# Reordering the seven block products of a gate/up unit in the FFN, on the tensor engine and in the scalar engine's PSUM copies

A Trainium2 kernel in raw Bass, reviewed for correctness before it was run.

## The reference

~~~python
import math
import jax
import jax.numpy as jnp
from jax import lax
import numpy as np
D_MODEL = 1024
BATCH = 1
SEQ = 256
DEPTH = 2
DEC_BATCH = 8
DEC_SEQ = 1
PAST_LEN = 2048
PAGE_SIZE = 128
RWKV_HEADS = 8
RWKV_HEAD_DIM = 64
RWKV_WIDTH = RWKV_HEADS * RWKV_HEAD_DIM
DECAY_LORA = 64
ICLR_LORA = 64
GATE_LORA = 128
GN_EPS = 64e-5
MLA_HEADS = 8
QK_NOPE_DIM = 64
QK_ROPE_DIM = 32
V_HEAD_DIM = 64
MLA_WIDTH = MLA_HEADS * V_HEAD_DIM
Q_LORA = 256
KV_LORA = 128
ROPE_THETA = 10000.0
MLA_SCALE = (QK_NOPE_DIM + QK_ROPE_DIM) ** -0.5
Q_BLOCK = 128
RWKV_PROJ = 3 * RWKV_WIDTH + DECAY_LORA + ICLR_LORA + GATE_LORA
MLA_PROJ = Q_LORA + KV_LORA + QK_ROPE_DIM
IN_PROJ = RWKV_PROJ + MLA_PROJ
MIX_WIDTH = RWKV_WIDTH + MLA_WIDTH
N_MEM = 256
MEM_HEADS = 4
MEM_HEAD_DIM = D_MODEL // MEM_HEADS
D_FF = 2816
RMS_EPS = 1e-6
kernel_name = 'hymba_rwkv7_mla_macaron_step'
def rmsnorm(x, g):
    xf = x.astype(jnp.float32)
    y = xf * lax.rsqrt(jnp.mean(xf * xf, axis=-1, keepdims=True) + RMS_EPS)
    return (y * g.astype(jnp.float32)).astype(x.dtype)
def swiglu_ffn(h, w_gate, w_up, w_down):
    return (jax.nn.silu(h @ w_gate) * (h @ w_up)) @ w_down
def rope(x, pos):
    half = QK_ROPE_DIM // 2
    inv_freq = ROPE_THETA ** (-jnp.arange(half, dtype=jnp.float32) / half)
    ang = pos.astype(jnp.float32)[:, None] * inv_freq[None, :]
    ang = ang.reshape((ang.shape[0],) + (1,) * (x.ndim - 3) + (half,))
    cos, sin = jnp.cos(ang), jnp.sin(ang)
    xf = x.astype(jnp.float32)
    x1, x2 = xf[..., :half], xf[..., half:]
    return jnp.concatenate([x1 * cos - x2 * sin, x1 * sin + x2 * cos], axis=-1).astype(x.dtype)
def token_shift(p, prev, mu):
    p_prev = jnp.concatenate([prev[:, None, :].astype(p.dtype), p[:, :-1]], axis=1)
    return p + (p_prev - p) * mu, p[:, -1]
def rwkv7_mix(p, s0, w0, w_up, a0, a_up, g_up, k_k, k_a, r_k, gn_w, gn_b):
    B, T, _ = p.shape
    H, N, W = RWKV_HEADS, RWKV_HEAD_DIM, RWKV_WIDTH
    o1 = 3 * W
    r = p[..., :W]
    k = p[..., W:2 * W]
    v = p[..., 2 * W:o1]
    wd = p[..., o1:o1 + DECAY_LORA]
    ad = p[..., o1 + DECAY_LORA:o1 + DECAY_LORA + ICLR_LORA]
    gd = p[..., o1 + DECAY_LORA + ICLR_LORA:]
    w_log = -jax.nn.softplus(-(w0 + jnp.tanh(wd) @ w_up)) - 0.5
    decay = jnp.exp(-jnp.exp(w_log.astype(jnp.float32)))
    a = jax.nn.sigmoid(a0 + ad @ a_up)
    g = jax.nn.sigmoid(gd) @ g_up
    heads = lambda t: t.astype(jnp.float32).reshape(B, T, H, N)
    kk = heads(k * k_k)
    kk = kk / jnp.maximum(jnp.linalg.norm(kk, axis=-1, keepdims=True), 1e-12)
    k = k * (1.0 + (a - 1.0) * k_a)
    r_h, k_h, v_h, a_h, w_h = heads(r), heads(k), heads(v), heads(a), heads(decay)
    b_h = kk * a_h
    def step(S, inp):
        r_t, w_t, k_t, v_t, kk_t, b_t = inp
        S_kk = jnp.einsum('bhvk,bhk->bhv', S, kk_t)
        S = S * w_t[:, :, None, :] - S_kk[..., None] * b_t[:, :, None, :] + v_t[..., None] * k_t[:, :, None, :]
        return S, jnp.einsum('bhvk,bhk->bhv', S, r_t)
    seq_first = lambda t: jnp.swapaxes(t, 0, 1)
    xs = (seq_first(r_h), seq_first(w_h), seq_first(k_h), seq_first(v_h), seq_first(kk), seq_first(b_h))
    s_last, o = lax.scan(step, s0.astype(jnp.float32), xs)
    o = seq_first(o)
    mean = jnp.mean(o, axis=-1, keepdims=True)
    var = jnp.mean(jnp.square(o - mean), axis=-1, keepdims=True)
    o = ((o - mean) * lax.rsqrt(var + GN_EPS)).reshape(B, T, W) * gn_w + gn_b
    bonus = jnp.sum(r_h * k_h * r_k, axis=-1, keepdims=True) * v_h
    out = (o + bonus.reshape(B, T, W)) * g
    return out.astype(p.dtype), s_last.astype(s0.dtype)
def mla_project(pm, pos, q_norm, w_uq, kv_norm, w_uk):
    B, T, _ = pm.shape
    c_q = rmsnorm(pm[..., :Q_LORA], q_norm)
    c_kv = rmsnorm(pm[..., Q_LORA:Q_LORA + KV_LORA], kv_norm)
    k_rope = rope(pm[..., Q_LORA + KV_LORA:], pos)
    q = (c_q @ w_uq).reshape(B, T, MLA_HEADS, QK_NOPE_DIM + QK_ROPE_DIM)
    q_rope = rope(q[..., QK_NOPE_DIM:], pos)
    q_lat = jnp.einsum('bthd,chd->bthc', q[..., :QK_NOPE_DIM], w_uk)
    return q_lat, q_rope, c_kv, k_rope
def mla_scores(q_lat, q_rope, c_kv, k_rope):
    s = jnp.einsum('bqhc,bkc->bhqk', q_lat, c_kv) + jnp.einsum('bqhr,bkr->bhqk', q_rope, k_rope)
    return s.astype(jnp.float32) * MLA_SCALE
def mla_attend_prompt(q_lat, q_rope, c_kv, k_rope):
    B, T, H, C = q_lat.shape
    nb = T // Q_BLOCK
    blocks = lambda t: jnp.moveaxis(t.reshape((B, nb, Q_BLOCK) + t.shape[2:]), 1, 0)
    k_pos = jnp.arange(T)
    def one_block(args):
        i, ql, qr = args
        s = mla_scores(ql, qr, c_kv, k_rope)
        q_pos = i * Q_BLOCK + jnp.arange(Q_BLOCK)
        s = jnp.where(k_pos[None, :] <= q_pos[:, None], s, -jnp.inf)
        pr = jax.nn.softmax(s, axis=-1).astype(c_kv.dtype)
        return jnp.einsum('bhqk,bkc->bqhc', pr, c_kv)
    o = lax.map(one_block, (jnp.arange(nb), blocks(q_lat), blocks(q_rope)))
    return jnp.moveaxis(o, 0, 1).reshape(B, T, H, C)
def mla_attend_sample(q_lat, q_rope, c_new, kr_new, ckv_past, kr_past):
    T = q_lat.shape[1]
    P = ckv_past.shape[1]
    s_past = mla_scores(q_lat, q_rope, ckv_past, kr_past)
    causal = jnp.tril(jnp.ones((T, T), dtype=bool))
    s_new = jnp.where(causal, mla_scores(q_lat, q_rope, c_new, kr_new), -jnp.inf)
    pr = jax.nn.softmax(jnp.concatenate([s_past, s_new], axis=-1), axis=-1).astype(c_new.dtype)
    return (jnp.einsum('bhqk,bkc->bqhc', pr[..., :P], ckv_past)
            + jnp.einsum('bhqk,bkc->bqhc', pr[..., P:], c_new))
def memory_kv(mem, g, w_k, w_v):
    m = rmsnorm(mem, g)
    shp = (mem.shape[0], mem.shape[1], MEM_HEADS, MEM_HEAD_DIM)
    return (m @ w_k).reshape(shp), (m @ w_v).reshape(shp)
def memory_cross_attend(h, mem_k, mem_v, w_q, w_o):
    B, T, _ = h.shape
    q = (h @ w_q).reshape(B, T, MEM_HEADS, MEM_HEAD_DIM)
    s = jnp.einsum('bthd,bmhd->bhtm', q, mem_k).astype(jnp.float32) * (MEM_HEAD_DIM ** -0.5)
    pr = jax.nn.softmax(s, axis=-1).astype(mem_v.dtype)
    return jnp.einsum('bhtm,bmhd->bthd', pr, mem_v).reshape(B, T, D_MODEL) @ w_o
def setup_inputs(seed: int = 0) -> dict:
    key = jax.random.key(seed)
    ks = iter(jax.random.split(key, 64))
    def nrm(shape, scale=1.0):
        return jax.random.normal(next(ks), shape, jnp.float32) * scale
    def gain(shape):
        return 1.0 + nrm(shape, 0.02)
    L, D = DEPTH, D_MODEL
    n_pages = PAST_LEN // PAGE_SIZE
    n_phys = (DEC_BATCH * n_pages * 5) // 4
    page_table = jax.random.permutation(next(ks), n_phys)[:DEC_BATCH * n_pages]
    page_table = page_table.reshape(DEC_BATCH, n_pages).astype(jnp.int32)
    return {
        'x_prompt': nrm((BATCH, SEQ, D)),
        'x_sample': nrm((DEC_BATCH, DEC_SEQ, D)),
        'cache_ckv': nrm((L, n_phys, PAGE_SIZE, KV_LORA)),
        'cache_krope': nrm((L, n_phys, PAGE_SIZE, QK_ROPE_DIM)),
        'state_wkv': nrm((L, DEC_BATCH, RWKV_HEADS, RWKV_HEAD_DIM, RWKV_HEAD_DIM), 0.3),
        'state_shift': nrm((L, DEC_BATCH, RWKV_PROJ)),
        'cache_mem_k': nrm((L, DEC_BATCH, N_MEM, MEM_HEADS, MEM_HEAD_DIM)),
        'cache_mem_v': nrm((L, DEC_BATCH, N_MEM, MEM_HEADS, MEM_HEAD_DIM)),
        'page_table': page_table,
        'mem_prompt': nrm((BATCH, N_MEM, D)),
        'norm_ffn1': gain((L, D)),
        'ffn1_w_gate': nrm((L, D, D_FF), D ** -0.5),
        'ffn1_w_up': nrm((L, D, D_FF), D ** -0.5),
        'ffn1_w_down': nrm((L, D_FF, D), D_FF ** -0.5),
        'norm_mix': gain((L, D)),
        'w_in': nrm((L, D, IN_PROJ), D ** -0.5),
        'shift_mu': jax.random.uniform(next(ks), (L, RWKV_PROJ), jnp.float32, 0.1, 0.9),
        'rwkv_w0': nrm((L, RWKV_WIDTH), 0.5),
        'rwkv_w_up': nrm((L, DECAY_LORA, RWKV_WIDTH), 0.5 * DECAY_LORA ** -0.5),
        'rwkv_a0': nrm((L, RWKV_WIDTH), 0.5),
        'rwkv_a_up': nrm((L, ICLR_LORA, RWKV_WIDTH), 0.5 * ICLR_LORA ** -0.5),
        'rwkv_g_up': nrm((L, GATE_LORA, RWKV_WIDTH), 2.0 * GATE_LORA ** -0.5),
        'rwkv_k_k': 0.85 + nrm((L, RWKV_WIDTH), 0.05),
        'rwkv_k_a': 1.0 + nrm((L, RWKV_WIDTH), 0.05),
        'rwkv_r_k': nrm((L, RWKV_HEADS, RWKV_HEAD_DIM), 0.1),
        'rwkv_gn_w': gain((L, RWKV_WIDTH)),
        'rwkv_gn_b': nrm((L, RWKV_WIDTH), 0.02),
        'mla_q_norm': gain((L, Q_LORA)),
        'mla_w_uq': nrm((L, Q_LORA, MLA_HEADS * (QK_NOPE_DIM + QK_ROPE_DIM)), Q_LORA ** -0.5),
        'mla_kv_norm': gain((L, KV_LORA)),
        'mla_w_uk': nrm((L, KV_LORA, MLA_HEADS, QK_NOPE_DIM), KV_LORA ** -0.5),
        'mla_w_uv': nrm((L, KV_LORA, MLA_HEADS, V_HEAD_DIM), KV_LORA ** -0.5),
        'w_out': nrm((L, MIX_WIDTH, D), MIX_WIDTH ** -0.5),
        'norm_cross': gain((L, D)),
        'norm_mem': gain((L, D)),
        'mem_w_q': nrm((L, D, D), D ** -0.5),
        'mem_w_k': nrm((L, D, D), D ** -0.5),
        'mem_w_v': nrm((L, D, D), D ** -0.5),
        'mem_w_o': nrm((L, D, D), D ** -0.5),
        'norm_ffn2': gain((L, D)),
        'ffn2_w_gate': nrm((L, D, D_FF), D ** -0.5),
        'ffn2_w_up': nrm((L, D, D_FF), D ** -0.5),
        'ffn2_w_down': nrm((L, D_FF, D), D_FF ** -0.5),
        'norm_final': gain((D,)),
    }
def reference(x_prompt, x_sample, cache_ckv, cache_krope, state_wkv, state_shift, cache_mem_k, cache_mem_v,
              page_table, mem_prompt,
              norm_ffn1, ffn1_w_gate, ffn1_w_up, ffn1_w_down, norm_mix, w_in, shift_mu,
              rwkv_w0, rwkv_w_up, rwkv_a0, rwkv_a_up, rwkv_g_up, rwkv_k_k, rwkv_k_a, rwkv_r_k, rwkv_gn_w, rwkv_gn_b,
              mla_q_norm, mla_w_uq, mla_kv_norm, mla_w_uk, mla_w_uv, w_out,
              norm_cross, norm_mem, mem_w_q, mem_w_k, mem_w_v, mem_w_o,
              norm_ffn2, ffn2_w_gate, ffn2_w_up, ffn2_w_down, norm_final):
    def trunk(x, pos, shift0, wkv0, mem_k, mem_v, attend):
        B, T, _ = x.shape
        ckvs, krs, wkvs, shifts = [], [], [], []
        for l in range(DEPTH):
            h = rmsnorm(x, norm_ffn1[l])
            x = x + 0.5 * swiglu_ffn(h, ffn1_w_gate[l], ffn1_w_up[l], ffn1_w_down[l])
            h = rmsnorm(x, norm_mix[l])
            proj = h @ w_in[l]
            p_rwkv, shift_last = token_shift(proj[..., :RWKV_PROJ], shift0[l], shift_mu[l])
            o_rwkv, wkv_last = rwkv7_mix(p_rwkv, wkv0[l], rwkv_w0[l], rwkv_w_up[l], rwkv_a0[l], rwkv_a_up[l],
                                         rwkv_g_up[l], rwkv_k_k[l], rwkv_k_a[l], rwkv_r_k[l],
                                         rwkv_gn_w[l], rwkv_gn_b[l])
            q_lat, q_rope, c_kv, k_rope = mla_project(proj[..., RWKV_PROJ:], pos, mla_q_norm[l], mla_w_uq[l],
                                                      mla_kv_norm[l], mla_w_uk[l])
            o_lat = attend(l, q_lat, q_rope, c_kv, k_rope)
            o_mla = jnp.einsum('bthc,chd->bthd', o_lat, mla_w_uv[l]).reshape(B, T, MLA_WIDTH)
            x = x + jnp.concatenate([o_rwkv, o_mla], axis=-1) @ w_out[l]
            h = rmsnorm(x, norm_cross[l])
            x = x + memory_cross_attend(h, mem_k[l], mem_v[l], mem_w_q[l], mem_w_o[l])
            h = rmsnorm(x, norm_ffn2[l])
            x = x + 0.5 * swiglu_ffn(h, ffn2_w_gate[l], ffn2_w_up[l], ffn2_w_down[l])
            ckvs.append(c_kv)
            krs.append(k_rope)
            wkvs.append(wkv_last)
            shifts.append(shift_last)
        return rmsnorm(x, norm_final), jnp.stack(ckvs), jnp.stack(krs), jnp.stack(wkvs), jnp.stack(shifts)
    Bp, Tp, _ = x_prompt.shape
    mem_k_list, mem_v_list = [], []
    for l in range(DEPTH):
        mk, mv = memory_kv(mem_prompt, norm_mem[l], mem_w_k[l], mem_w_v[l])
        mem_k_list.append(mk)
        mem_v_list.append(mv)
    new_mem_k_prompt = jnp.stack(mem_k_list)
    new_mem_v_prompt = jnp.stack(mem_v_list)
    y_prompt, new_ckv_prompt, new_krope_prompt, new_wkv_prompt, new_shift_prompt = trunk(
        x_prompt, jnp.arange(Tp),
        jnp.zeros((DEPTH, Bp, RWKV_PROJ), x_prompt.dtype),
        jnp.zeros((DEPTH, Bp, RWKV_HEADS, RWKV_HEAD_DIM, RWKV_HEAD_DIM), state_wkv.dtype),
        new_mem_k_prompt, new_mem_v_prompt,
        lambda l, ql, qr, c, k: mla_attend_prompt(ql, qr, c, k))
    Bd, Td, _ = x_sample.shape
    past_len = page_table.shape[1] * PAGE_SIZE
    def attend_sample(l, ql, qr, c, k):
        ckv_past = cache_ckv[l, page_table].reshape(Bd, past_len, KV_LORA)
        kr_past = cache_krope[l, page_table].reshape(Bd, past_len, QK_ROPE_DIM)
        return mla_attend_sample(ql, qr, c, k, ckv_past, kr_past)
    y_sample, new_ckv_sample, new_krope_sample, new_wkv_sample, new_shift_sample = trunk(
        x_sample, past_len + jnp.arange(Td), state_shift, state_wkv, cache_mem_k, cache_mem_v, attend_sample)
    return (y_prompt, y_sample, new_ckv_prompt, new_krope_prompt, new_wkv_prompt, new_shift_prompt,
            new_mem_k_prompt, new_mem_v_prompt, new_ckv_sample, new_krope_sample, new_wkv_sample, new_shift_sample)
_drawn_inputs = setup_inputs
def setup_inputs(seed=0):
    import zlib
    import numpy as np
    out = dict(_drawn_inputs(seed))
    spreads = {}
    factors = {'cache_krope': 3.705,
     'norm_ffn1': 3.015,
     'rwkv_k_k': 3.164,
     'rwkv_gn_w': 2.78,
     'rwkv_gn_b': 2.702,
     'mla_q_norm': 8.0,
     'mla_kv_norm': 3.182,
     'norm_cross': 8.0,
     'norm_mem': 2.871,
     'norm_ffn2': 5.306,
     'norm_final': 2.772}
    for name, (base, spread) in spreads.items():
        noise = np.random.default_rng([zlib.crc32(name.encode()), seed]).standard_normal(out[name].shape)
        drawn = base * np.exp(spread * noise) if base else spread * noise
        out[name] = jnp.asarray(drawn.astype(out[name].dtype))
    for name, factor in factors.items():
        out[name] = (out[name] * factor).astype(out[name].dtype)
    return out
~~~

## The kernel before

This version passed the check below.

Parts that the change does not touch are left out, as marked.

~~~python
from contextlib import ExitStack
import numpy as np
import concourse.bass as bass
from concourse import mybir
ALU = mybir.AluOpType
ACT = mybir.ActivationFunctionType
AX = mybir.AxisListType
F32 = mybir.dt.float32
I32 = mybir.dt.int32
P = 128
DEPTH, D, SEQ, NS = 2, 1024, 256, 8
NT = SEQ + NS
KD = D // P
FF = 2816
KF = FF // P
HT = NT // 2
KH = KD // 2
PAIRS = KD // 2
PARTS = (4, 4, 3)
NU, NC3 = KF, 3 * PAIRS
H, HD = 8, 64
NJ = H // 2
RW = 14
NOPE, ROPE, CL = 64, 32, 128
QT = 2
PAST, PAGE = 2048, 128
JS = PAST // P
REC = 2 * CL + ROPE
SLOTS = 4
CHUNK = 64
LEVELS = 6
MH, MD, NM = 4, 256, 256
MLA_SCALE = (NOPE + ROPE) ** -0.5
MEM_SCALE = MD ** -0.5
RMS_EPS, GN_EPS = 1e-6, 64e-5
DECAY_C = float(np.exp(-0.5))
NEG = -1e30
VEC = {}
# ... lines 39 to 42 left out
NV = sum(t for _, t in VEC.values())
CON = {}
# ... lines 45 to 48 left out
NC_ = sum(t for _, t in CON.values())
SW = {}
# ... lines 51 to 53 left out
NSW = sum(t for _, t in SW.values())
C_IN, C_OUT, C_Q, C_MEMK, C_MEMV, C_O = 0, 9, 13, 17, 21, 25
C_BLOCKS = 29
C_SLOTS = 2
C_EARLY = C_OUT + 2
SP_PAGES = 16
RECORDS = 4
LAG = 0
NEAR = 12
FIRST = 1
GATE_BANKS = (1, 7, 5, 6)
MIXED = [12, 13, 4, 5, 6, 7, 0, 1, 2, 3, 8, 9, 10, 11]
EARLY = 3 * CHUNK
UNITS = [(0, 0, 4), (0, 4, 4)] + [(1, h, 2) for h in range(0, H, 2)]
# ... lines 68 to 94 left out
MILESTONES = {
# ... lines 96 to 104 left out
MILESTONE_OF = {name: shared for shared, names in MILESTONES.items() for name in names.split()}
# ... lines 106 to 126 left out
def build(nc, t, totals):
# ... lines 128 to 130 left out
    def signal(name):
# ... lines 132 to 135 left out
        if name not in signals:
            unit = 16 if "loaded" in name or "spread" in name or "stored" in name else 1
            signals[name] = Signal(name, ctx.enter_context(nc.semaphore(name)), totals.get(name, (0, 0)), where, unit)
        return signals[name]
    def sbuf(name, shape, dtype=F32):
        return ctx.enter_context(nc.sbuf_tensor(name, shape, dtype))
    with ctx:
        ctx.enter_context(nc.allow_non_contiguous_dma("small strided pieces"))
        bank = [ctx.enter_context(nc.psum_tensor(f"bank{i}", [P, 512], F32)) for i in range(8)]
# ... lines 145 to 160 left out
        ARENA = 25140
        arena = sbuf("arena", [P, ARENA])
        vec_dram = nc.dram_tensor("sample_vectors", (6, NS, H * HD), F32, kind="Internal").ap()
        out_dram = nc.dram_tensor("sample_outputs", (NS, H * HD), F32, kind="Internal").ap()
# ... lines 165 to 184 left out
        MIX = r.at
# ... lines 186 to 206 left out
        RECORDS_AT = r.at
# ... lines 208 to 235 left out
        AR = r.take(NJ, 2, SEQ)
# ... lines 237 to 240 left out
        MB = [r.take(2, NJ, 2, CHUNK) for _ in range(2)]
        MK = [r.take(2, NJ, 2, CHUNK) for _ in range(2)]
        Ml = [r.take(H, CHUNK) for _ in range(2)]
        X = [r.take(H, CHUNK) for _ in range(2)]
        XT = [r.take(H, CHUNK) for _ in range(2)]
        Y = [dinv.rearrange("p j t -> p (j t)")[:, 512 * T:512 * T + 512] for T in range(2)]
        U = [Kt.rearrange("p j t -> p (j t)")[:, 512 * T:512 * T + 512] for T in range(2)]
        G = [dex.rearrange("p j t -> p (j t)")[:, 512 * T:512 * T + 512] for T in range(2)]
        squared = p[:, 8:12, :].rearrange("p j t -> p (j t)")
        Zd = G[0]
        WT = [Ml[n // 2].rearrange("p m t -> p (m t)")[:, 256 * (n % 2):256 * (n % 2) + 256] for n in range(4)]
        Z = [None] + [a.rearrange("p m t -> p (m t)") for a in X]
# ... lines 253 to 261 left out
        S = r.take(32, HD)
# ... lines 263 to 291 left out
        KT = r.take(KD, NM)
        V = r.take(2, D)
# ... lines 294 to 308 left out
        scratch = sq[:, 3:KD, :].rearrange("p k n -> p (k n)")
        left = [scratch[:, 660 * u:660 * u + 2 * HT] for u in range(2)]
        right = [scratch[:, 660 * u + 2 * HT:660 * u + 660] for u in range(2)]
        first_product, crossed = scratch[:, 660:660 + HT], scratch[:, 660 + HT:660 + 3 * HT]
        def quarter(slot, i, j):
# ... lines 314 to 323 left out
        SCORE_BANKS = (4, 5, 0, 1)
# ... lines 325 to 465 left out
                    pool.dma_start(S, t["state_wkv"][layer].rearrange("b h (a v) k -> (b h a) v k", a=2)))
                wait_apart(pool, stored.at(3))
                def compact(T):
                    return MB[T].rearrange("p o j a t -> p (o j) a t")[:, :, 0, :]
                def mask(ap):
                    return ap.rearrange("p (o n) -> p o n", o=1).broadcast_to([P, H, CHUNK])
                def keep_level(T, n):
                    signal("level_ready").by(
                        nc.gpsimd.tensor_tensor(Ml[T], compact(T), mask(c("lvl", LEVELS)[:, n, :]), ALU.mult))
                wait_apart(pool, (signal("constants_loaded").sem, 16))
                for T in range(2):
                    wait_apart(pool, signal("mb_out").at(T + 1))
                    keep_level(T, 1)
                    chain(nc.gpsimd.tensor_tensor(XT[T], compact(T), mask(c("lvl", LEVELS)[:, 0, :]), ALU.mult))
                    chain(nc.gpsimd.tensor_tensor(XT[T], XT[T], mask(c("eye")), ALU.add), signal("xt_begun"))
                wait_apart(pool, signal("state_loaded").at(1))
                wait_apart(pool, signal("rkr_ready").at(1))
                signal("state_loaded").by(pool.dma_start(early_block, t["blocks"][layer, C_EARLY]))
                for n in range(2, LEVELS):
                    for T in range(2):
                        wait_apart(pool, signal("y_ready").at(2 * (n - 2) + T + 1))
                        keep_level(T, n)
                wait_apart(pool, signal("so_ready").at(1))
                signal("so_spread").by(
                    pool.dma_start(out_dram.rearrange("b (g v) -> (b g) v", v=32), so))
                wait_apart(pool, signal("so_spread").at(1))
                signal("so_loaded").by(pool.dma_start(so_tok[0:NS, :], out_dram))
                wait_apart(pool, signal("z_out").at(4))
                stored.by(pool.dma_start(t["o_wkv"][layer], Z[4].rearrange("p (j v) -> p j v", j=NJ)))
                wait_apart(pool, stored.at(4))
                def load_keys(b):
                    signal(f"mem_k_loaded{b}").by(
                        pool.dma_start(mem_slot(b), t["mem_k"][layer, b].rearrange("p a b -> p (a b)")))
                wait_apart(pool, signal("rwkv_ready").at(4))
                for b in range(4, NS):
                    load_keys(b)
                wait_apart(pool, signal("mix_ready").at(6))
                signal("mem_loaded").by(pool.dma_start(memg, t["mem"]))
                wait_apart(pool, signal("state_ready").at(1))
                stored.by(pool.dma_start(t["o_wkv_s"][layer], S.rearrange("p a b -> p (a b)")))
                wait_apart(pool, stored.at(5))
                for b in (2, 3):
                    load_keys(b)
                for b in range(NS):
                    wait_apart(pool, signal("mem_k_used").at(b + 1))
                    signal(f"mem_v_loaded{b}").by(
                        pool.dma_start(mem_slot(b), t["mem_v"][layer, b].rearrange("p a b -> p (a b)")))
                wait_apart(pool, signal("kt_out").at(KD))
                stored.by(pool.dma_start(t["o_mem_k"][layer], KT))
                wait_apart(pool, signal("v_out").at(8))
                stored.by(pool.dma_start(t["o_mem_v"][layer], V))
                wait_apart(pool, stored.at(7))
            use_register(pool)
            where["phase"] = "after"
            wait_apart(pool, signal("root_ready").at(1))
            for k in range(5, KD):
                signal("final_share").by(nc.gpsimd.tensor_tensor(hT[:, k, :], hT[:, k, :], rstd[:], ALU.mult))
        @block.tensor
        def _(pe):
            def sum_squares(into=6, memory=False):
                signal("sumsq_ready").by(mm(bank[into][:, 0:NT], ones[:], mem_squares if memory else squares))
            def sum_rows(into=6):
                for n, rows in enumerate((squares, sq[:, 0, :], sq[:, 1, :])):
                    last = mm(bank[into][:, 0:NT], ones[:], rows, n == 0, n == 2)
                signal("sumsq_ready").by(last)
            def keep_warm(times, n=7):
                for _ in range(times):
                    mm(bank[n][:, 0:NT], ones[:], con[:, 0:NT])
            def ffn(f):
                def multiply(out, weights, operands, start=True, stop=True, ready=None):
                    for k, rhs in enumerate(operands):
                        for name, at in (ready or {}).get(k, ()):
                            pe.wait_ge(*signal(name).at(at))
                        last = nc.tensor.matmul(out, tile_of(weights, k), rhs, start=start and k == 0,
                                                stop=stop and k == len(operands) - 1, skip_group_check=True)
                    return last
                def h_half(j, half):
                    return [halves(hT[:, KH * j + k, :])[half] for k in range(KH)]
                def h_sum(kind):
                    return [h_t[:, kind, k, :] for k in range(KH)]
                def unit(slot, u, n, loads, times=1):
                    a, c, bd = product[u]
                    w = unit_slots[slot]
                    s3, s2, s4 = (sums[u][:, kind, :] for kind in range(3))
                    at = NU * f + n + 1
                    def p1(ready=None):
                        pe.wait_ge(*signal(f"unit_loaded{slot}").at(loads))
                        signal("product1_ready").by(multiply(a[:, 0:HT], quarter(w, 0, 0), h_half(0, 0), ready=ready), times)
                    def p5(ready=None):
                        pe.wait_ge(*signal("unit_sums_begun").at(at - 1))
                        signal("product2_ready").by(multiply(c[:, 0:HT], quarter(w, 1, 0), h_sum(0), ready=ready), times)
                    def p2(ready=None):
                        multiply(bd[:, 0:HT], quarter(w, 0, 1), h_half(1, 0), ready=ready)
                    def p6():
                        pe.wait_ge(*signal("unit_sums_ready").at(at - 1))
                        pe.wait_ge(*signal("copied1").at(at))
                        signal("product3_ready").by(multiply(a[:, 0:HT], s2, h_sum(2), start=False), times)
                    def p4():
                        signal("product4_ready").by(multiply(bd[:, HT:NT], quarter(w, 1, 1), h_sum(3)), times)
                    def p3():
                        pe.wait_ge(*signal("copied2").at(at))
                        signal("product5_ready").by(multiply(c[:, 0:HT], s4, h_half(1, 1), start=False), times)
                    def p7():
                        pe.wait_ge(*signal("copied3").at(at))
                        signal("unit_used").by(multiply(a[:, 0:HT], s3, h_sum(1), start=False), times)
                    return p1, p5, p2, p6, p4, p3, p7
                def begin():
                    h0, t0 = 24 if f else 0, 4 if f else 0
                    one = unit(2, 0, 0, (NU // 4 + 1) * f)
                    two = unit(3, 1, 1, (NU // 4 + 1) * f + 1)
                    if f:
                        pe.wait_ge(*signal("cross_added").at(5))
                    else:
                        pe.wait_ge(*signal("pair_read").at(-1))
                    p1, p5, p2, p6, p4, p3, p7 = one
                    p1({k: [("h_ready", h0 + k + 1 - KD)] for k in range(KH)})
                    if f:
                        pe.wait_ge(*signal("cross_added").at(6))
                    p5({k: [("t_ready", t0 + k // 2 + 1 - 4)] for k in (0, 2)})
                    if f:
                        pe.wait_ge(*signal("cross_added").at(8))
                    else:
                        pe.wait_ge(*signal("pair_read").at(0))
                    two[0]()
                    p2({k: [("h_ready", h0 + KH + k + 1 - KD)] for k in range(KH)})
                    pe.wait_ge(*signal("unit_sums_ready").at(NU * f))
                    p3()
                    if f:
                        pe.wait_ge(*signal("squares_added").at(3 * KD))
                        sum_squares()
                    else:
                        pe.wait_ge(*signal("part_added").at(0))
                        pe.wait_ge(*signal("last_squared").at(0))
                        sum_rows()
                    for k in range(2):
                        pe.wait_ge(*signal("t_ready").at(t0 + k - 1))
                    p6()
                    p4()
                    p7()
                    for product_of in two[1:]:
                        product_of()
                def part(m, e, c, times):
                    x, y, z = product[e]
                    w = down_slots[c]
                    d = 3 * m + c
                    s3, s2, s4 = (sums[(e + c) % 2][:, kind, 0:PARTS[c] * P] for kind in range(3))
                    first, last = c == 0, c == 2
                    qs = [sum(PARTS[:c]) + k for k in range(PARTS[c])]
                    def h(j, half):
                        return [halves(hidden[:, 2 * n + j, :])[half] for n in qs]
                    def ht(kind):
                        return [hidden_t[:, n, kind, :] for n in qs]
                    pe.wait_ge(*signal(f"down_loaded{c}").at(PAIRS * f + m + 1))
                    pe.wait_ge(*signal("hidden_ready").at(NU * f + 2 * (qs[-1] + 1)))
                    multiply(x[:, 0:HT], quarter(w, 0, 0), h(0, 0), first, last)
                    pe.wait_ge(*signal("part_sums_begun").at(NC3 * f + d + 1))
                    multiply(y[:, 0:HT], quarter(w, 1, 0), ht(0), first, last)
                    multiply(x[:, HT:2 * HT], quarter(w, 0, 1), h(1, 0), False, last)
                    pe.wait_ge(*signal("part_sums_ready").at(NC3 * f + d + 1))
                    multiply(x[:, 2 * HT:3 * HT], s2, ht(2), False, last)
                    multiply(y[:, HT:2 * HT], s3, ht(1), False, last)
                    multiply(z[:, 0:HT], s4, h(1, 1), first, last)
                    signal("part_used").by(multiply(z[:, HT:2 * HT], quarter(w, 1, 1), ht(3), False, last), times)
                begin()
                with pe.Fori(0, NU // 4) as i:
                    for n in range(4):
                        pe.wait_ge(*signal("unit_read").at(NU * f + 4 * i + n + 1))
                        for product_of in unit(n, n % 2, 4 * i + n + 2,
                                               (NU // 4 + n // 2) * f + i + 1 + n // 3, NU // 4):
                            product_of()
                wait_apart(pe, signal("unit_read").at(NU * f + NU - 1))
                with pe.Fori(0, PAIRS // 2) as i:
                    for e in range(2):
                        if e:
                            pe.wait_ge(*signal("unit_read").at(NU * f + NU))
                        pe.wait_ge(*signal("pair_read").at(PAIRS * f + 2 * i + e - 1))
                        for c in range(3):
                            part(2 * i + e, e, c, PAIRS // 2)
            def block_of(n):
                if n == C_EARLY:
                    wait_apart(pe, signal("state_loaded").at(2))
                    return early_block
                _, slot, k = place(n)
                pe.wait_ge(*signal(f"block_loaded{slot}").at(k))
                return ring_c[:, slot, :]
            def project(first, tile, n, rhs, ready, width=NT, h=None):
                blk = first + tile // 2
                if tile % 2 == 0:
                    block_of(blk)
                w = ring_c[:, place(blk)[1], :].rearrange("p (u k n) -> p u k n", u=2, k=KD)
                for k in range(KD):
                    if h is not None and tile == 0:
                        pe.wait_ge(*signal("h_ready").at(h + k + 1))
                    last = mm(bank[n][:, 0:width], w[:, tile % 2, k, :], rhs[:, k, 0:width], k == 0, k == KD - 1)
                signal(ready).by(last)
                return last
            def gate(n):
                if n == 0:
                    pe.wait_ge(*signal("small_loaded").at(2))
                    pe.wait_ge(*signal("kr_ready").at(1))
                    pe.wait_ge(*signal("lora_ready").at(2))
                if n >= 2:
                    pe.wait_ge(*signal("wa_out").at(n - 1))
                i, j = n % 2, n // 2
                signal("wa_ready").by(mm(bank[6 + n % 2][:, 0:NT], sw("wa_up")[64 * i:64 * i + 64, j * P:j * P + P],
                                         lora[64 * i:64 * i + 64, :]))
            def key_norm(j):
                if j == 0:
                    pe.wait_ge(*signal("kk_squared").at(1))
                if j < 2:
                    pe.wait_ge(*signal("wa_out").at(7 + j))
                else:
                    pe.wait_ge(*signal("kk_norm_out").at(j - 1))
                signal("kk_norm").by(mm(bank[6 + j % 2][:, 0:NT], c("blk"), w2[:, j, :]))
            def mixing():
                pe.wait_ge(signal("constants_loaded").sem, 16)
                pe.wait_ge(*signal("pair_read").at(PAIRS - 1))
                w = block_of(C_IN).rearrange("p (u k n) -> p u k n", u=2, k=KD)
                for ks in (range(0, 6), range(6, KD)):
                    for n in range(2):
# ... lines 686 to 1104 left out
            def cross():
# ... lines 1106 to 1144 left out
                        last = tp(bank[6 + u % 2][:, i * P:i * P + P], m_prob[:, u, i * P:i * P + P])
                    signal("m_prob_t_ready").by(last)
                def sample_turns():
                    pe.wait_ge(*signal("ms_prob_ready").at(1))
                    for n in range(4):
                        for i in range(4):
                            b, mt = 2 * n + i // 2, i % 2
                            last = tp(bank[SCORE_BANKS[n]][:, i * P:i * P + P], m_rows[:, b, mt * P:mt * P + P])
                        signal("m_pt_ready").by(last)
                def sample_values(b):
                    if b == 0:
                        pe.wait_ge(*signal("m_prob_t_out").at(4))
                    pe.wait_ge(*signal(f"mem_v_loaded{b}").at(1))
                    pe.wait_ge(*signal("m_pt_out").at(b // 2 + 1))
                    if b >= 4 and b % 2 == 0:
                        pe.wait_ge(*signal("ms_outputs").at(b // 2 - 1))
                    v_b = mem_slot(b).rearrange("p (m n) -> p m n", m=2)
                    for h in range(MH):
                        out = bank[6 + b // 2 % 2][32 * h:32 * h + 32, (b % 2) * MD:(b % 2) * MD + MD]
                        for mt in range(2):
                            last = mm(out, m_pt[:, b, mt, h:h + 1].broadcast_to([P, 32]),
                                      v_b[:, mt, h * MD:h * MD + MD], mt == 0, mt == 1)
                    signal("mem_v_used").by(last)
                def output_turn(n):
                    pe.wait_ge(*signal("ms_outputs").at(4 if n >= 2 else n + 1))
                    for i in range(4):
                        b, dt = 2 * n + i // 2, i % 2
                        last = tp(bank[(2, 3, 6, 7)[n]][:, i * P:i * P + P], m_rows[:, b, dt * P:dt * P + P])
                    signal("mo_turned").by(last)
                pe.wait_ge(*signal("memg_ready").at(1))
                for n in range(KD):
                    pe.wait_ge(*signal("mq_out" if n < 4 else "kt_out").at(n + 5 if n < 4 else n - 3))
                    project(C_MEMK, n, n % 4, memg, "kt_ready", NM)
                    sample_scores(n)
                    if n in (5, 6):
                        prompt_scores(n - 5)
                prompt_scores(2)
                prompt_scores(3)
                for n in range(8):
                    T = n % 2
                    w = (block_of(C_MEMV + n // 2) if T == 0 else w)
                    wv = w.rearrange("p (k n) -> p k n", k=KD)
                    if n >= 2:
                        pe.wait_ge(*signal("v_out").at(n - 1))
                    for k in range(KD):
                        last = mm(bank[2 + T][:, 0:256], memg[:, k, T * P:T * P + P], wv[:, k, :], k == 0, k == KD - 1)
                    signal("v_ready").by(last)
                    if n == 1:
                        pe.wait_ge(*signal("ms_rows").at(4))
                    if 1 <= n < 5:
                        prompt_turn(n - 1)
                    if n == 4:
                        sample_turns()
                    for b in {5: (0, 1), 6: (2, 3), 7: (4, 5, 6, 7)}.get(n, ()):
                        sample_values(b)
                pe.wait_ge(*signal("v_out").at(8))
                for k in range(KD):
                    if k >= 4:
                        pe.wait_ge(*signal("mo_out").at(k - 3))
                    for mt in range(2):
                        last = mm(bank[SCORE_BANKS[k % 4]][:, 0:SEQ], V[:, mt, k * P:k * P + P], m_prob_t[:, k // 2, mt, :],
                                  mt == 0, mt == 1)
                    signal("mo_ready").by(last)
                    if k >= 4:
                        output_turn(k - 4)
                pe.wait_ge(*signal("mo_out").at(KD + 4))
                for n in range(KD):
                    if n >= 4:
                        pe.wait_ge(*signal("cross_added").at(n - 3))
                    project(C_O, n, n % 4, o, "cross_ready")
            where["phase"] = "before"
            for name in ['unit_used'] * 4 + ['part_used', 'cross_ready']:
                signal(name).grant(pe)
            pe.wait_ge(*signal("ones_ready").at(1))
            keep_register(pe)
            where["phase"] = "layer"
            with pe.Fori(0, DEPTH) as layer:
                where["layer"] = layer
                ffn(0)
                mixing()
                rwkv()
                mix_out()
                cross()
                ffn(1)
            use_register(pe)
            where["phase"] = "after"
            pe.wait_ge(*signal("part_added").at(0))
            pe.wait_ge(*signal("last_squared").at(0))
            sum_rows()
        @block.scalar
        def _(act):
            chain = Chain(act, signal("act_step"))
            def run(out, in_, func=ACT.Copy, done=None, **more):
                chain(nc.scalar.activation(out, in_, func, **more), signal(done) if done else None)
            def root(ap):
                k = signal("root_ready").count[where["phase"]] + 1
                act.wait_ge(*signal("inverse_ready").at(k))
                run(ap, ap, ACT.Sqrt, "root_ready")
            def root_of_norm(width=NT):
                run(spare[:, 0:1], spare[:, 0:1], ACT.Sqrt)
                root(rstd[:, 0:width])
            def ffn(f):
                def copies(u, n, which, times=1):
                    a, c, bd = product[u]
                    for k, out, in_ in ((1, left[u][:, 0:HT], a[:, 0:HT]), (2, right[u][:, 2 * HT:3 * HT], c[:, 0:HT]),
                                        (3, left[u][:, HT:2 * HT], a[:, 0:HT]), (4, right[u][:, 0:2 * HT], bd[:, 0:2 * HT])):
                        if k in which:
                            act.wait_ge(*signal(f"product{k}_ready").at(NU * f + n + 1))
                            signal(f"copied{k}").by(nc.scalar.activation(out, in_, ACT.Copy), times)
                def gated(u, n, times=1):
                    act.wait_ge(*signal("gate_scaled").at(NU * f + n + 1))
                    signal("silu_ready").by(nc.scalar.activation(silu[:, u, :], silu[:, u, :], ACT.Silu), times)
                run(spare[:, 0:1], spare[:, 0:1], ACT.Sqrt)
                copies(0, 0, (1, 2, 3, 4))
                root(rstd[:, 0:NT])
                run(spare[:, 0:1], spare[:, 0:1], ACT.Silu)
                copies(1, 1, (1,))
                gated(0, 0)
                copies(1, 1, (2, 3, 4))
                wait_apart(act, signal("product4_ready").at(NU * f + 2))
                with act.Fori(0, NU // 4) as i:
                    for n in range(4):
                        copies(n % 2, 4 * i + n + 2, (1,), NU // 4)
                        gated((n + 1) % 2, 4 * i + n + 1, NU // 4)
                        copies(n % 2, 4 * i + n + 2, (2, 3, 4), NU // 4)
                gated(1, NU - 1)
                for m in range(PAIRS):
                    act.wait_ge(*signal("part_used").at(NC3 * f + 3 * m + 3))
                    act.wait_ge(*signal("pair_read").at(PAIRS * f + m))
                    signal("first_copied").by(nc.scalar.activation(first_product, product[m % 2][0][:, 0:HT], ACT.Copy))
                act.wait_ge(*signal("last_added").at(f + 1))
                signal("last_squared").by(nc.scalar.activation(
                    sq[:, 0:2, :].rearrange("p a n -> p (a n)"), xT[:, KD - 2:KD, :].rearrange("p a n -> p (a n)"), ACT.Square))
            def mixing():
                act.wait_ge(*signal("proj_out").at(3))
                run(sq[:, 0:QT, :].rearrange("p a b -> p (a b)"), cq.rearrange("p a b -> p (a b)"),
                    ACT.Square, "mla_sq_ready")
                run(sq[:, QT, :], ckv, ACT.Square, "mla_sq_ready")
                root(mla_r[:, 0, :])
                root(mla_r[:, 1, :])
                act.wait_ge(*signal("shifted").at(1))
                run(lora[0:64, :], p[0:64, 12, :], ACT.Tanh, "lora_ready")
                run(lora[64:P, :], p[64:P, 12, :], ACT.Copy, "lora_ready")
                for i in range(2 * NJ):
                    act.wait_ge(*signal("wa_ready").at(i + 1))
                    run((iclr if i % 2 else w1)[:, i // 2, :], bank[6 + i % 2][:, 0:NT], done="wa_out")
                    if i == 5:
                        act.wait_ge(*signal("kk_raw").at(1))
                        run(w2.rearrange("p a b -> p (a b)"), kk.rearrange("p a b -> p (a b)"), ACT.Square, "kk_squared")
                for j in range(NJ):
                    run(w1[:, j, :], w1[:, j, :], ACT.Sigmoid, bias=v("w0", j),
                        done="decay_ready" if j == NJ - 1 else None)
                for j in range(NJ):
                    run(iclr[:, j, :], iclr[:, j, :], ACT.Sigmoid, bias=v("a0", j),
                        done="iclr_ready" if j == NJ - 1 else None)
                act.wait_ge(*signal("shifted").at(2))
                run(p[:, 13, :], p[:, 13, :], ACT.Sigmoid, done="gd_ready")
                run(spare[:, 0:1], spare[:, 0:1], ACT.Sqrt)
                act.wait_ge(*signal("kk_norm_out").at(NJ))
                run(w2.rearrange("p a b -> p (a b)"), w2.rearrange("p a b -> p (a b)"), ACT.Sqrt, "kk_rooted")
                for j in range(NJ + 2):
                    act.wait_ge(*signal("q_ready").at(j + 1))
                    run(qn[:, j, :] if j < NJ else qr_raw[:, j - NJ, :], bank[j][:, 0:NT], done="q_out")
                for h in range(H):
                    act.wait_ge(*signal("qlat_ready").at(h + 1))
                    run(qlat[:, h, :], bank[h % 4][:, 0:NT], done="qlat_out")
                run(spare[:, 0:1], spare[:, 0:1], ACT.Exp)
                def exponentials(u):
                    act.wait_ge(*signal("score_max_ready").at(u + 1))
                    nh = UNITS[u][2]
                    n = 512 // nh
                    for i in range(nh):
                        row = prob[:, u % 2, i * n:i * n + n]
                        run(row, row, ACT.Exp, "exp_ready" if i == nh - 1 else None, scale=MLA_SCALE,
                            bias=stat[:, 2 * (u % 2), i:i + 1], accum_out=stat[:, 2 * (u % 2) + 1, i:i + 1])
                def turned(u):
                    act.wait_ge(*signal("prob_t_ready").at(u + 1))
                    run(prob_t[:, u % 3, :], bank[3][:, 0:512], done="prob_t_out")
                def latents(u):
                    qt, h0, nh = UNITS[u]
                    act.wait_ge(*signal("olat_ready").at(u + 1))
                    n = nh * P
                    run(olat[:, h0:h0 + nh, qt * P:qt * P + P],
                        bank[5][:, 0:n].rearrange("p (h q) -> p h q", h=nh), done="olat_out")
                def shares(b):
                    act.wait_ge(*signal("s_bias_ready").at(b + 1))
                    if b >= 2:
                        act.wait_ge(*signal("pt_ready").at(b - 1))
                    run(s_prob[:, b % 2, :], bank[0][:, 0:512], ACT.Exp, "s_exp_ready", scale=MLA_SCALE,
                        bias=s_bias[:, b:b + 1], accum_out=s_sum[:, b:b + 1])
                def decay_powers(T):
                    cols = slice(T * P, T * P + P)
                    act.wait_ge(*signal("decays").at(T + 1))
                    run(dex[:, :, cols], dex[:, :, cols], ACT.Exp)
                    run(dinv[:, :, cols], cum[:, :, cols], ACT.Exp, scale=-1.0)
                    run(din[:, :, cols], cum[:, :, cols], ACT.Exp, "decays_ready")
                def gate_rows(first):
                    act.wait_ge(*signal("gate_up").at(first // 2 + 1))
                    run(gate[:, first, :], bank[GATE_BANKS[first]][:, 0:NT])
                    run(gate[:, first + 1, :], bank[GATE_BANKS[first + 1]][:, 0:NT], done="gate_out")
                units = len(UNITS)
                for m in range(NS + LAG):
                    b = m - LAG
                    if b >= 0:
                        shares(b)
                    if b == NS - 1:
                        act.wait_ge(*signal("sv_turned").at(1))
                        run(sv_tok[0:6 * NS, :], bank[3][0:6 * NS, 0:512], done="sv_tok_ready")
                        act.wait_ge(*signal("s_gaps").at(1))
                        run(s_share.rearrange("p a h -> p (a h)"), s_share.rearrange("p a h -> p (a h)"), ACT.Exp,
                            "s_shares")
# ... lines 1356 to 1494 left out
        def _(dve):
# ... lines 1496 to 1555 left out
            def ffn(f, gain):
# ... lines 1557 to 1564 left out
                def joined(n):
                    u, q = n % 2, n // 2
                    a, c, bd = product[u]
                    at = NU * f + n + 1
                    gate, up = silu[:, u, :], hidden[:, n, :]
                    dve.wait_ge(*signal("copied4").at(at))
                    tt(gate[:, 0:HT], left[u][:, 0:HT], right[u][:, 0:HT], ALU.add)
                    dve.wait_ge(*signal("product5_ready").at(at))
                    tt(gate[:, HT:NT], left[u][:, HT:NT], c[:, 0:HT], ALU.add)
                    tt(gate, gate, rstd[:], ALU.mult, "gate_scaled")
                    dve.wait_ge(*signal("unit_used").at(at))
                    tt(up.rearrange("p (a t) -> p a t", a=2), right[u][:, HT:3 * HT].rearrange("p (a t) -> p a t", a=2),
                       over(a[:, 0:HT], P, 2, HT), ALU.add, "unit_read")
                    dve.wait_ge(*signal("silu_ready").at(at))
# ... lines 1579 to 1590 left out
                def join_pair(m):
                    one, two, three = product[m % 2]
                    dve.wait_ge(*signal("first_copied").at(PAIRS * f + m + 1))
                    tt(y[:, 0:NT].rearrange("p (a t) -> p a t", a=2), over(first_product, P, 2, HT),
                       one[:, HT:3 * HT].rearrange("p (a t) -> p a t", a=2), ALU.add)
                    tt(crossed.rearrange("p (a t) -> p a t", a=2), over(y[:, HT:NT], P, 2, HT),
                       two[:, 0:2 * HT].rearrange("p (a t) -> p a t", a=2), ALU.add)
# ... lines 1598 to 2119 left out
def kernel(**inputs):
# ... lines 2121 to 2123 left out
    L = DEPTH
# ... lines 2125 to 2172 left out
    for _ in range(2):
        nc = bacc.Bacc("TRN2", target_bir_lowering=False, num_devices=1)
        t = {k: nc.dram_tensor(f"in_{k}", v.shape, mybir.dt.from_np(v.dtype), kind="ExternalInput").ap()
             for k, v in arrays.items()}
        t.update({k: nc.dram_tensor(f"out_{k}", s, F32, kind="ExternalOutput").ap() for k, s in outs.items()})
# ... lines 2178 to 2192 left out
~~~

## The change

Each FFN unit is a block scheme of seven products over three PSUM banks, and the scalar engine copies partial results out between accumulations. The change issues the independent product `p4`, which needs neither the weight sums nor an earlier copy, ahead of `p6`, which waits for both. This gives the tensor engine work while `copied1` and `unit_sums_ready` arrive. The scalar engine's copies follow the same order, so the `bd` bank is evacuated before the second copy of `a`.

~~~diff
--- before.py
+++ after.py
@@ -567,18 +567,18 @@
                         signal("product5_ready").by(multiply(c[:, 0:HT], s4, h_half(1, 1), start=False), times)
                     def p7():
                         pe.wait_ge(*signal("copied3").at(at))
                         signal("unit_used").by(multiply(a[:, 0:HT], s3, h_sum(1), start=False), times)
-                    return p1, p5, p2, p6, p4, p3, p7
+                    return p1, p5, p2, p4, p6, p3, p7
                 def begin():
                     h0, t0 = 24 if f else 0, 4 if f else 0
                     one = unit(2, 0, 0, (NU // 4 + 1) * f)
                     two = unit(3, 1, 1, (NU // 4 + 1) * f + 1)
                     if f:
                         pe.wait_ge(*signal("cross_added").at(5))
                     else:
                         pe.wait_ge(*signal("pair_read").at(-1))
-                    p1, p5, p2, p6, p4, p3, p7 = one
+                    p1, p5, p2, p4, p6, p3, p7 = one
                     p1({k: [("h_ready", h0 + k + 1 - KD)] for k in range(KH)})
                     if f:
                         pe.wait_ge(*signal("cross_added").at(6))
                     p5({k: [("t_ready", t0 + k // 2 + 1 - 4)] for k in (0, 2)})
@@ -1246,9 +1246,9 @@
             def ffn(f):
                 def copies(u, n, which, times=1):
                     a, c, bd = product[u]
                     for k, out, in_ in ((1, left[u][:, 0:HT], a[:, 0:HT]), (2, right[u][:, 2 * HT:3 * HT], c[:, 0:HT]),
-                                        (3, left[u][:, HT:2 * HT], a[:, 0:HT]), (4, right[u][:, 0:2 * HT], bd[:, 0:2 * HT])):
+                                        (4, right[u][:, 0:2 * HT], bd[:, 0:2 * HT]), (3, left[u][:, HT:2 * HT], a[:, 0:HT])):
                         if k in which:
                             act.wait_ge(*signal(f"product{k}_ready").at(NU * f + n + 1))
                             signal(f"copied{k}").by(nc.scalar.activation(out, in_, ACT.Copy), times)
                 def gated(u, n, times=1):
~~~

## The check

The check is the build for the chip, then a run in the instruction-level simulator with its race detector on. The run must end, and the outputs must be finite and agree with the reference within bounds. The ways it can end:

A. it passes
B. a data race: two accesses to the same memory (SBUF, PSUM or DRAM) that nothing orders, a PSUM bank conflict among them
C. a semaphore race: a wait that different increments can meet, or an increment or clear that is not ordered with a wait and can change what the wait sees
D. deadlock or hang: instructions wait on each other for ever, whether the build finds the cycle, the simulator stops, or the run times out
E. NaN or inf turns up in an output or on the way
F. wrong values: finite, but they differ from the reference by more than the check allows
G. a read of memory that was never written or still holds another tile's data, or an access out of bounds
H. the build refuses the kernel: no space, an operand or instruction that the hardware rules do not allow, or a check of the builder such as low-precision accumulation
I. the chip stops the program with an error

## The review, before the run

**What moved.** In steady state the tensor engine now issues p1, p5, p2, p4, p6, p3, p7. The scalar engine copies in the order 1, 2, 4, 3. `begin()` unpacks the tuple in the new order, so its names still match. It keeps its own call order for unit 0, with p3 first and then p6, p4, p7. The vector engine's `joined` is not changed.

**`left[u]` and `right[u]`: least trust.** HT = 132 and NT = 264.
- Copy 1 writes `left[u][:, 0:HT]`.
- Copy 3 writes `left[u][:, HT:2*HT]`, which is the same range as `left[u][:, HT:NT]`.
- Copy 4 writes `right[u][:, 0:2*HT]`.

The reader is `joined(n)`:
- `dve.wait_ge(*signal("copied4").at(at))`, then `left[0:HT] + right[0:HT]`.
- `dve.wait_ge(*signal("product5_ready").at(at))`, then `tt(gate[:, HT:NT], left[u][:, HT:NT], c[:, 0:HT], ALU.add)`.

The second add reads what copy 3 wrote, and no line here waits for `copied3`. In the old order copy 3 preceded copy 4 on the scalar engine, so `copied4` covered it. Now `copied4` fires before copy 3 is issued.

Other edges that might order the read:
- `product5_ready` comes from p3, which waits only for `copied2`. p3 follows p6 on the tensor engine, but that proves only that copy 3's input exists, not that the copy has run.
- `copied3` is awaited by p7. Its `unit_used` reaches the vector engine only after the second add and `gate_scaled`.
- `silu_ready` is later still, because the scalar engine's `gated` itself waits for `gate_scaled`.

So copy 3's write and the vector read of `left[u][:, HT:NT]` have no order.

**Timing.** In the loop, copy 3 races four matmuls of p3 and may often win. Unit 0 is worse: `begin()` runs p3 before p6, so `product5_ready` is already met when `copied4` arrives. Only the short first add separates `copied4` from the bad read, while copy 3 is just starting. A late copy would give stale scratch in the gate. The race detector needs only the missing order.

**Checked and safe.**
- `a`: p1 sets it, p6 waits for `copied1`, and p7 waits for `copied3`. Copy 3 still waits for `product3_ready`, so it reads the sum after p6 and before p7.
- `c`: p3 still waits for `copied2`.
- `bd`: p2 and p4 both start fresh in disjoint columns. p4's start clears bits but not p2's data, and nothing accumulates onto p2 afterwards. Copy 4 waits for p4.
- Reuse of `bd` two units later waits for `unit_read`, which follows the `copied4` wait in `joined`.
- p4's operands: `quarter(w, 1, 1)` is covered by the `unit_loaded` wait in p1. `h_sum(3)` is covered by the `t_ready` waits in `begin()`. It uses no weight sums, so moving it ahead of `unit_sums_ready` loses nothing.
- Deadlock: p4 and p6 need neither `copied3` nor `copied4`. Copies 4 and 3 therefore both get their inputs, and p7 then gets `copied3`. The same holds in `begin()`, where p6 and p4 both precede p7.
- Counts: each product and copy signal still increments once per unit, 22 per FFN, with the same `times`. The next unit's p4 cannot overtake the wait for this one, because p7 waits for `copied3`, which now follows copy 4.
- Shapes, dtypes and the summation order within each accumulated bank are unchanged.

**Chances.** A 4%, B 87%, C 2%, D 1%, E 2%, F 2%, G 1%, H 1%, I 0%.

Forecast: B

## The result

The version failed with a data race.

~~~text
RaceCondition: Single-core race (core 0)
READ(sq) without proper synchronization with prior op WRITE(sq) which is Activation instruction #18, but this READ is only synchronized with Activation instructions through #17.
Prior Instruction I-6146 : ACT Activation wait:S[product3_ready]>=R[Activation_tmp_6135] out=[dt.float32@sq_set+1584:[[2112, 128], [1, 132]]] in=[dt.float32@bank3_set:[[512, 128], [1, 132]], 0, 1, 0] func=ActivationFunctionType.Copy  update:S[copied3]++1
Current Instruction I-7548 : DVE TensorTensor wait:S[product5_ready]>=R[DVE_tmp_7471] out=[dt.float32@arena_set+6204:[[25140, 128], [1, 132]]] in=[dt.float32@sq_set+1584:[[2112, 128], [1, 132]], dt.float32@bank4_set:[[512, 128], [1, 132]]] op=AluOpType.add  update:S[dve_step]++1
~~~

## The repair

A later version passed the same check. Against the failing version:

~~~diff
--- before.py
+++ after.py
@@ -1561,19 +1561,19 @@
                     else:
                         dve.wait_ge(*signal("part_used").at(NC3 * f + d - 1))
                     dve.wait_ge(*signal(f"down_loaded{c}").at(PAIRS * f + d // 3 + 1))
                     weight_sums(down_slots[c], [sums[d % 2][:, kind, 0:PARTS[c] * P] for kind in range(3)], "part")
                 def joined(n):
                     u, q = n % 2, n // 2
                     a, c, bd = product[u]
                     at = NU * f + n + 1
                     gate, up = silu[:, u, :], hidden[:, n, :]
-                    dve.wait_ge(*signal("copied4").at(at))
+                    dve.wait_ge(*signal("copied3").at(at))
                     tt(gate[:, 0:HT], left[u][:, 0:HT], right[u][:, 0:HT], ALU.add)
                     dve.wait_ge(*signal("product5_ready").at(at))
                     tt(gate[:, HT:NT], left[u][:, HT:NT], c[:, 0:HT], ALU.add)
                     tt(gate, gate, rstd[:], ALU.mult, "gate_scaled")
                     dve.wait_ge(*signal("unit_used").at(at))
                     tt(up.rearrange("p (a t) -> p a t", a=2), right[u][:, HT:3 * HT].rearrange("p (a t) -> p a t", a=2),
                        over(a[:, 0:HT], P, 2, HT), ALU.add, "unit_read")
                     dve.wait_ge(*signal("silu_ready").at(at))
                     tt(up, up, gate, ALU.mult)
~~~

## Why

**The fault.** The change swaps the last two entries of the scalar engine's copy list, so `copies` now runs 1, 2, 4, 3. Copy 3 is `(3, left[u][:, HT:2 * HT], a[:, 0:HT])`. Its consumer is the second add of `joined`:

`tt(gate[:, HT:NT], left[u][:, HT:NT], c[:, 0:HT], ALU.add)`

HT is 132 and NT is 264, so both lines name the same columns of `left[u]`.

Before the add, `joined` waits only for `copied4` and `product5_ready`. In the old order copy 3 came before copy 4 on the same engine, so `copied4` also vouched for copy 3. In the new order `copied4` is raised one copy earlier and says nothing about copy 3.

`product5_ready` does not fill the gap. It is raised by p3, which waits for `copied2`. In every unit but unit 0, p3 follows p6 in the tensor engine's order, which shows that copy 3's input exists, not that copy 3 has run. In unit 0, `begin()` runs p3 before p6, so there it does not show even that.

**The message.** `scratch` begins at column 3 × 264 = 792 of `sq`. `left[1]` begins at 792 + 660 = 1452, and its second half at 1452 + 132 = 1584. Both instructions name `sq_set+1584` with 132 elements. The write waits on `product3_ready` and raises `copied3`, so it is copy 3. The read waits on `product5_ready` and adds a bank, so it is the second add of `joined`, with u = 1. "Only synchronized with Activation instructions through #17", with the write as #18, fits copy 4 directly followed by copy 3.

**The repair.** One line changes: the first wait in `joined` becomes `dve.wait_ge(*signal("copied3").at(at))`. Copy 3 is now the last of a unit's four copies, so this one wait covers copies 1, 2 and 4 as well. It therefore also covers the `right[u][:, 0:HT]` that the first add reads from copy 4. This is a real ordering between write and read, so it cures the race and does not merely silence the check.

It adds no cycle: the repaired version passed the check. Copy 3 needs `product3_ready` from p6, whose own waits are for `unit_sums_ready` and `copied1`. In the version before the change, `copied4` already came after copy 3, so the first add waited for both copies there too. Its price is that the first add now starts after copy 3, although it needs only copies 1 and 4.

The tensor engine's reorder, `return p1, p5, p2, p4, p6, p3, p7`, and the matching unpacking in `begin()` remain in the passing version. They are not at fault. The new copy order also stays; only the wait that relied on the old one changed.

A finer variant would keep the `copied4` wait and add one for `copied3` before the second add (not run).

**Not settled.** The report does not show whether the simulated add actually read old data: the detector objects to the missing order, and no comparison of outputs is printed.

## On a chip

It could do harm: the Trainium skill's architecture page says the engines run in parallel and synchronise only through semaphores, so the vector engine could add old contents of `left[u]` and put wrong values into the gate half with no error. Whether copy 3 would lose that race on silicon is not shown by any run.

## The review in hindsight

The review was right. The deciding step was matching the columns that copy 3 writes with those the second add reads, then testing each wait in `joined` against the new copy order: "Now `copied4` fires before copy 3 is issued." Following `product5_ready` back to p3, whose own wait is for `copied2`, closed the one other wait that `joined` makes before that add.

One side claim is weak: "Unit 0 is worse". In the scalar engine's `ffn`, all four copies of unit 0 come before `root(rstd[:, 0:NT])`, whose Sqrt raises `root_ready`. `joined` multiplies by `rstd[:]` with no wait for `root_ready` inside it, so a wait for that root most likely stands ahead of `joined(0)`, in lines left out. Such a wait would also cover unit 0's copy 3.

The report fits this reading, since the pair it names has u = 1. Unit 1's copies 2, 4 and 3 come after the root and have no such cover. The forecast did not depend on the point.

## What to carry to other kernels

One semaphore wait often vouches for earlier compute instructions on the engine that raised it; DMAs issued from one engine may complete out of order and need not give such cover. When instructions on an engine are reordered, list every wait on their signals in the other engines and ask which writes each wait was covering through program order. If a wait stood for the last of a group, consider moving it to the new last one, and check that this closes no cycle. A signal showing that a copy's input is ready does not show that the copy has run.
